# A change to a kernel

A Trainium2 kernel in Tile for eight cores. Each change is traced through the code before it is run; then its result is given, and at the end why.

## The inputs

From the reference program:

~~~python
D_MODEL = 1024
BATCH = 1
SEQ = 256
DEPTH = 2
D_MIX = D_MODEL
N_ATTN_HEADS = 8
HEAD_DIM = 64
D_ATTN = N_ATTN_HEADS * HEAD_DIM
D_LRU = D_MIX - D_ATTN
N_LRU_BLOCKS = 8
LRU_BLOCK = D_LRU // N_LRU_BLOCKS
CONV_WIDTH = 4
LRU_C = 8.0
DILATED_PATTERNS = ((128, 1), (512, 4), (2048, 16))
N_BUCKETS = 32
MAX_DISTANCE = 2048
D_IN = 3 * D_ATTN + 2 * D_LRU
D_FF_DENSE = 2816
N_EXPERTS = 8
TOP_K = 2
D_FF_EXPERT = 3584
N_DENSE = (DEPTH + 1) // 2
N_MOE = DEPTH // 2
DEEPNORM_ALPHA = (2.0 * DEPTH) ** 0.25
DEEPNORM_BETA = (8.0 * DEPTH) ** -0.25
LN_EPS = 1e-5
RMS_EPS = 1e-6
NEG_INF = -1e30
kernel_name = 'hybrid_rglru_dilated_attn_moe'
f32 = jnp.float32
_drawn_inputs = setup_float32
def setup_float32(seed: int = 0) -> dict:
    key = jax.random.key(0)
    ks = jax.random.split(key, 24)
    nrm = lambda k, shape, scale: jax.random.normal(k, shape, f32) * scale
    a0 = jax.random.uniform(ks[9], (DEPTH, D_LRU), f32, minval=0.9, maxval=0.999)
    s0 = a0 ** (1.0 / LRU_C)
    return {
        'x': nrm(ks[0], (BATCH, SEQ, D_MODEL), 1.0),
        'w_in': nrm(ks[1], (DEPTH, D_MODEL, D_IN), D_MODEL ** -0.5),
        'conv_w': nrm(ks[2], (DEPTH, CONV_WIDTH, 1, D_LRU), CONV_WIDTH ** -0.5),
        'conv_b': nrm(ks[3], (DEPTH, D_LRU), 0.01),
        'w_a': nrm(ks[4], (DEPTH, N_LRU_BLOCKS, LRU_BLOCK, LRU_BLOCK), LRU_BLOCK ** -0.5),
        'b_a': nrm(ks[5], (DEPTH, D_LRU), 0.01),
        'w_x': nrm(ks[6], (DEPTH, N_LRU_BLOCKS, LRU_BLOCK, LRU_BLOCK), LRU_BLOCK ** -0.5),
        'b_x': nrm(ks[7], (DEPTH, D_LRU), 0.01),
        'lru_lambda': jnp.log(s0) - jnp.log1p(-s0),
        'rel_bias': nrm(ks[8], (N_BUCKETS, N_ATTN_HEADS), 0.5),
        'g_attn': 1.0 + nrm(ks[10], (DEPTH, D_ATTN), 0.02),
        'g_lru': 1.0 + nrm(ks[11], (DEPTH, D_LRU), 0.02),
        'w_out': nrm(ks[12], (DEPTH, D_MIX, D_MODEL), D_MIX ** -0.5 * DEEPNORM_BETA),
        'ln1_g': 1.0 + nrm(ks[13], (DEPTH, D_MODEL), 0.02),
        'ln1_b': nrm(ks[14], (DEPTH, D_MODEL), 0.01),
        'ln2_g': 1.0 + nrm(ks[15], (DEPTH, D_MODEL), 0.02),
        'ln2_b': nrm(ks[16], (DEPTH, D_MODEL), 0.01),
        'ffn_w_gate': nrm(ks[17], (N_DENSE, D_MODEL, D_FF_DENSE), D_MODEL ** -0.5),
        'ffn_w_up': nrm(ks[18], (N_DENSE, D_MODEL, D_FF_DENSE), D_MODEL ** -0.5),
        'ffn_w_down': nrm(ks[19], (N_DENSE, D_FF_DENSE, D_MODEL), D_FF_DENSE ** -0.5 * DEEPNORM_BETA),
        'router_w': nrm(ks[20], (N_MOE, D_MODEL, N_EXPERTS), D_MODEL ** -0.5),
        'moe_w_gate': nrm(ks[21], (N_MOE, N_EXPERTS, D_MODEL, D_FF_EXPERT), D_MODEL ** -0.5),
        'moe_w_up': nrm(ks[22], (N_MOE, N_EXPERTS, D_MODEL, D_FF_EXPERT), D_MODEL ** -0.5),
        'moe_w_down': nrm(ks[23], (N_MOE, N_EXPERTS, D_FF_EXPERT, D_MODEL), D_FF_EXPERT ** -0.5 * DEEPNORM_BETA),
    }
def setup_float32(seed=0):
    import zlib
    import numpy as np
    out = dict(_drawn_inputs(seed))
    spreads = {}
    factors = {'b_a': 22.949, 'b_x': 8.0, 'g_attn': 6.386, 'g_lru': 11.953}
    for name, (base, spread) in spreads.items():
        noise = np.random.default_rng([zlib.crc32(name.encode()), seed]).standard_normal(out[name].shape)
        drawn = base * np.exp(spread * noise) if base else spread * noise
        out[name] = __import__('jax').numpy.asarray(drawn.astype(out[name].dtype))
    for name, factor in factors.items():
        out[name] = (out[name] * factor).astype(out[name].dtype)
    return out
def setup_inputs():
    return {k: jnp.asarray(v).astype(jnp.bfloat16) for k, v in setup_float32(0).items()}
~~~

## The kernel

This version passes the check below. Parts that the changes do not touch are left out, as marked.

~~~python
import numpy as np
import ml_dtypes
import concourse.bass as bass
from concourse import mybir
BF = mybir.dt.bfloat16
F32 = mybir.dt.float32
AF = mybir.ActivationFunctionType
OP = mybir.AluOpType
AX = mybir.AxisListType
M8 = ("core_a", "core_b", "hbm")
G = [list(range(8))]
ALPHA = 4.0 ** 0.25
FS = 352
ES = 448
def input_shard_spec():
    return {
        "conv_w": (None, None, None, M8),
        "conv_b": (None, M8),
        "w_a": (None, M8, None, None),
        "b_a": (None, M8),
        "w_x": (None, M8, None, None),
        "b_x": (None, M8),
# ... lines 23 to 32 left out
def _bucket(d):
    max_exact = 16
    dd = np.maximum(d, 1).astype(np.float32)
    large = max_exact + (np.log(dd / max_exact) / np.log(2048 / max_exact) * 16).astype(np.int32)
    large = np.minimum(large, 31)
    return np.where(d < max_exact, d, large).astype(np.int32)
def _consts():
    m = np.arange(384)
    d = 255 - m
    c = (((d >= 0) & (d <= 128)).astype(np.float64)
         + ((d >= 0) & (d % 4 == 0)) + ((d >= 0) & (d % 16 == 0)))
    ok = c > 0
    oh = np.zeros((32, 384), np.float32)
    b = _bucket(np.clip(d, 0, None))
    oh[b[ok], m[ok]] = 1.0
    lc = np.where(ok, np.log(np.maximum(c, 1)), -1e30).astype(np.float32)[None]
    bf = ml_dtypes.bfloat16
    big = np.zeros((128, 1024), np.float32)
    big[:, 0:128] = np.eye(128)
    big[:, 128:256] = 1 / 1024
    big[:, 256:384] = 1.0
    big[:, 384:512] = np.triu(np.ones((128, 128)), 1)
    big[0:32, 512:896] = oh
    big[:64, 896] = 1
    big[64:, 897] = 1
    big[0:16:2, 900:901] = 1
    return dict(big=big.astype(bf), lc=lc, anti=np.eye(128, dtype=np.float32)[::-1].copy(), sel=_sel().astype(bf))
def _sel():
    s = np.zeros((16, 256))
    s[0::2, :128] = 1 / 512
    s[1::2, 128:] = 1 / 512
    return s
def kernel(tc, ins, outs):
    nc = tc.nc
    V, S, P, T, SY = nc.vector, nc.scalar, nc.gpsimd, nc.tensor, nc.sync
    out = outs[0]
    cst = _consts()
    cd = {k: nc.inline_tensor(v, name="c_" + k) for k, v in cst.items()}
    dram = lambda t: t if isinstance(t, bass.AP) else t.ap()
    L = slice(64, 128)
    H = slice(0, 64)
    with tc.sbuf_pool(name="keep", bufs=1) as kp, \
            tc.tile_pool(name="slots", bufs=6) as sp, \
            tc.psum_pool(name="ps", bufs=1) as pp, \
            tc.tile_pool(name="dr", bufs=1, space=bass.MemoryType.DRAM) as dp:
        def bank(i, dt=F32):
            n = 512 if dt == F32 else 1024
            return pp.tile([128, n], dt, name=f"bk{i}", tag=f"b{i}")
        def tl(shape, dt, tag, bufs=1):
            return kp.tile(shape, dt, name=tag, tag=tag, bufs=bufs)
        def slot():
            return sp.tile([128, 11264], BF, name="slot", tag="slot")
        def big():
            return tl([128, 5120], BF, "big", 2)
        def coll(*pairs):
            with tc.collective(replica_groups=G, shared_outs=[o for o, _, _ in pairs], sems=len(pairs)) as cc:
                incs = [cc.remote_dma_broadcast_einops(o, i, remote_sem=m, **kw) for m, (o, i, kw) in zip(cc.sems, pairs)]
                for m, n, (o, _, _) in zip(cc.sems, incs, pairs):
                    cc.wait_inc(m, n, acquire=[o])
        def halves(fn):
            return fn(V, slice(0, 5)), fn(P, slice(5, 8))
        x_tok = tl([128, 2, 1024], BF, "xtok")
        SY.dma_start(out=x_tok[:], in_=ins["x"][0].rearrange("(a p) d -> p a d", p=128))
        pid = nc.partition_id()
        idt = kp.tile([128, 128], BF, name="idt")
        ident = idt[:]
        S.dma_start(out=ident, in_=dram(cd["big"])[:, 0:128])
        wz = kp.tile([128, 512], BF, name="wz")
        V.memset(wz[:], 0.0)
        def warmup(n, src=None, b=7):
            src = wz[:] if src is None else src
            t = bank(b)
            for _ in range(n):
                T.matmul(t[:, 0:src.free_size()], lhsT=wz[:, 0:128], rhs=src, start=True, stop=True)
        warmup(9)
        wt0 = big()
        sa_ = slot()
        sb_ = slot()
# ... lines 111 to 117 left out
        def after(d_, dep):
            if dep is not None:
                tc.add_manual_dep(d_.ins, dep.ins.name, mybir.DependencyInfo(mybir.DependencyClass.Sync, mybir.DependencyReason.DATA))
        def load_wi(l, dep=None):
            s_ = ins["w_in"][l].rearrange("(k p) (b c) -> p k b c", p=128, c=512)
            for n in (3, 4, 0, 1, 2):
                after(SY.dma_start(out=wi[l][n], in_=s_[:, :, n, bass.ds(pid * 64, 64)]), dep)
        def load_wo(l, dep=None):
            s_ = ins["w_out"][l].rearrange("(h r c) d -> h c r d", h=2, r=8)
            for h in range(2):
                after(SY.dma_start(out=wo[l][64 * h:64 * h + 64], in_=s_[h]), dep)
        load_wi(0)
        rb = kp.tile([32, 1], BF, name="rb")
        S.dma_start(out=rb[:], in_=ins["rel_bias"][:, :])
        prm = kp.tile([18, 128], BF, name="prm")
        V.memset(prm[:], 0.0)
        P.dma_start(out=prm[0:8, 0:64], in_=ins["conv_w"].rearrange("l k o c -> (l k o) c"))
        for j, k in enumerate(("conv_b", "b_a", "b_x", "lru_lambda")):
            P.dma_start(out=prm[8 + 2 * j:10 + 2 * j, 0:64], in_=ins[k][:, :])
        S.dma_start(out=prm[16:18, 0:64], in_=ins["g_attn"][:, bass.ds(pid * 64, 64)])
        S.dma_start(out=prm[16:18, 64:128], in_=ins["g_lru"][:, bass.ds(pid * 64, 64)])
        wax = []
        for l in range(2):
            w = kp.tile([64, 2, 64], BF, name=f"wax{l}")
            P.dma_start(out=w[:, 0, :], in_=ins["w_a"][l, 0])
            P.dma_start(out=w[:, 1, :], in_=ins["w_x"][l, 0])
            wax.append(w)
        lc = tl([1, 384], F32, "gl")
        S.dma_start(out=lc[:], in_=dram(cd["lc"]))
        cb_ = kp.tile([128, 896], BF, name="cb_")
        S.dma_start(out=cb_[:], in_=dram(cd["big"])[:, 128:1024])
        meanc, ones, tri = (cb_[:, i * 128:(i + 1) * 128] for i in range(3))
        ohc, ind = cb_[0:32, 384:768], cb_[:, 768:770]
        anti = kp.tile([128, 128], F32, name="anti")
        S.dma_start(out=anti[:], in_=dram(cd["anti"]))
        prl = kp.tile([64, 128], BF, name="prl")
        for j, k in enumerate(("ln1_g", "ln1_b", "ln2_g", "ln2_b")):
            P.dma_start(out=prl[16 * j:16 * j + 16, :], in_=ins[k].rearrange("l (r c) -> (l r) c", c=128))
        sel = kp.tile([16, 256], BF, name="sel")
        P.dma_start(out=sel[:], in_=dram(cd["sel"]))
        b6 = bank(6)
        T.matmul(b6[0:1, 0:384], lhsT=rb[:], rhs=ohc, start=True, stop=True)
        rr = tl([1, 384], F32, "av")
        V.tensor_tensor(out=rr[:], in0=b6[0:1, 0:384], in1=lc[:], op=OP.add)
        rrd = dp.tile([1, 384], F32, name="rrd")
        S.dma_start(out=rrd[:], in_=rr[:])
        tp = tl([128, 256], F32, "uc")
        ra = rrd[:]
        S.dma_start(out=tp[:], in_=bass.AP(ra.tensor, ra.offset, [[1, 128], [1, 256]]))
        rw = kp.tile([128, 8, 8], BF, name="rw")
        P.dma_start(out=rw[:], in_=ins["router_w"][0].rearrange("(k p) e -> p k e", p=128))
        fg = sa_[:, 0:2816].rearrange("p (k f) -> p k f", k=8)
        fu = sa_[:, 2816:5632].rearrange("p (k f) -> p k f", k=8)
        fd = sa_[:, 5632:8704].rearrange("p (k d) -> p k d", k=3)
        pieces = []
        def add_piece(dst, src_):
            pieces.append((dst, src_))
        for wt, nm in ((fg, "ffn_w_gate"), (fu, "ffn_w_up")):
            s_ = ins[nm][0].rearrange("(k p) f -> p k f", p=128)
            for k in (0, 4):
                add_piece(wt[:, k:k + 4], s_[:, k:k + 4])
# ... lines 179 to 181 left out
        def expert_pieces(e, t=None):
            t = t or slot()
            gu_ = t[:, 0:7168].rearrange("p (k f) -> p k f", k=8)
            dn = t[:, 7168:11264].rearrange("p (k d) -> p k d", k=4)
            wsl[e] = (gu_, dn, t)
            for m, nm in ((0, "moe_w_gate"), (448, "moe_w_up")):
                s_ = ins[nm][0, e].rearrange("(k p) f -> p k f", p=128)
                for k in (0, 4):
                    add_piece(gu_[:, k:k + 4, m:m + 448], s_[:, k:k + 4])
            s_ = ins["moe_w_down"][0, e]
            add_piece(dn[:, 0:2], s_[0:256].rearrange("(k p) d -> p k d", p=128))
            add_piece(dn[:, 2], s_[256:384])
            add_piece(dn[0:64, 3], s_[384:448])
            P.memset(dn[64:128, 3], 0.0)
        def issue(n, dep=None):
            for _ in range(min(n, len(pieces))):
                dst, s_ = pieces.pop(0)
                after(SY.dma_start(out=dst, in_=s_), dep)
        eps6 = kp.tile([128, 1], F32, name="eps6")
        V.memset(eps6[:], 1e-6)
        pr = kp.tile([128, 18], F32, name="pr")
        lnp = kp.tile([128, 64], F32, name="lnp")
        lru = kp.tile([128, 8, 2], F32, name="lru")
        warm = kp.tile([128, 2], F32, name="warm")
        gl2 = kp.tile([128, 2], F32, name="gl2")
        toep = kp.tile([128, 256], F32, name="toep")
        def params():
            pb = bank(7, BF)
            T.transpose(pb[:, 0:18], prm[:, :], ident[0:18, 0:18])
            V.tensor_copy(pr[:], pb[:, 0:18])
            pb = bank(5, BF)
            T.transpose(pb[:, 0:64], prl[:, :], ident[0:64, 0:64])
            V.tensor_copy(lnp[:], pb[:, 0:64])
            lam = pr[H, 14:16]
            V.tensor_scalar(out=lru[H, 3], in0=lam, scalar1=-1.0, scalar2=None, op0=OP.mult)
            V.tensor_tensor(out=lru[H, 4], in0=lru[H, 3], in1=lam, op=OP.min)
            S.activation(lru[H, 5], lru[H, 4], AF.Exp)
            S.activation(lru[H, 6], lru[H, 5], AF.Ln, bias=1.0)
            S.activation(warm[H, :], lru[H, 6], AF.Exp)
            V.scalar_tensor_tensor(out=lru[H, 7], in0=lru[H, 3], scalar=0.0, in1=lru[H, 6], op0=OP.max, op1=OP.add)
            V.tensor_scalar(out=lru[H, 0], in0=lru[H, 7], scalar1=-4.0, scalar2=None, op0=OP.mult)
            V.tensor_scalar(out=lru[H, 1], in0=pr[H, 10:12], scalar1=0.5, scalar2=None, op0=OP.mult)
            V.tensor_scalar(out=lru[H, 2], in0=pr[H, 12:14], scalar1=0.5, scalar2=None, op0=OP.mult)
            V.tensor_scalar(out=gl2[L, :], in0=pr[L, 16:18], scalar1=0.5, scalar2=None, op0=OP.mult)
            b6 = bank(6)
            tpm = T.matmul(b6[:, 0:256], lhsT=anti[:], rhs=tp[:], start=True, stop=True)
            V.tensor_copy(toep[:], b6[:, 0:256])
            return tpm
        xT0 = tl([128, 8, 256], BF, "xa", 2)
        for a in range(2):
            for h in range(2):
                b = bank(a * 2 + h, BF)
                for k in range(4):
                    T.transpose(b[:, k * 128:(k + 1) * 128], x_tok[:, a, (h * 4 + k) * 128:(h * 4 + k + 1) * 128], ident)
                (V.tensor_copy if h else S.copy)(xT0[:, h * 4:(h + 1) * 4, a * 128:(a + 1) * 128], b[:, 0:512].rearrange("p (k t) -> p k t", k=4))
        xo = tl([128, 8, 32], F32, "xn", 2)
        V.tensor_copy(xo[:], xT0[:, :, bass.ds(pid * 32, 32)])
        def layernorm(l, which, z):
            zs = tl([128, 8, 2, 32], BF, "zs")
            S.copy(zs[:, :, 0, :], z[:])
            halves(lambda E, k: E.tensor_tensor(out=zs[:, k, 1, :], in0=z[:, k], in1=z[:, k], op=OP.mult))
            b = bank(7)
            for k in range(8):
                T.matmul(b[:, 0:64], lhsT=meanc, rhs=zs[:, k].rearrange("p a t -> p (a t)"), start=(k == 0), stop=(k == 7))
            st = tl([128, 4, 32], F32, "st")
            V.tensor_copy(st[:, 0], b[:, 0:32])
            V.tensor_tensor(out=st[:, 2], in0=st[:, 0], in1=st[:, 0], op=OP.mult)
            V.scalar_tensor_tensor(out=st[:, 2], in0=b[:, 32:64], scalar=1e-5, in1=st[:, 2], op0=OP.add, op1=OP.subtract)
            S.activation(st[:, 3], st[:, 2], AF.Sqrt)
            o = 32 * which + 8 * l
            zg = tl([128, 8, 32], F32, "zg")
            n = lambda k: k.stop - k.start
            col = lambda t, k: t.to_broadcast([128, n(k), 32])
            gb = lambda o, k: lnp[:, o + k.start:o + k.stop].unsqueeze(2).to_broadcast([128, n(k), 32])
            halves(lambda E, k: E.tensor_tensor(out=z[:, k], in0=z[:, k], in1=col(st[:, 0:1], k), op=OP.subtract))
            halves(lambda E, k: E.tensor_tensor(out=zg[:, k], in0=z[:, k], in1=gb(o, k), op=OP.mult))
            V.reciprocal(st[:, 1], st[:, 3])
            halves(lambda E, k: E.tensor_tensor(out=zg[:, k], in0=zg[:, k], in1=col(st[:, 1:2], k), op=OP.mult))
            xb = tl([128, 8, 32], BF, "xb", 2)
            xd, _ = halves(lambda E, k: E.tensor_tensor(out=xb[:, k], in0=zg[:, k], in1=gb(o + 16, k), op=OP.add))
            xn = tl([128, 8, 32], F32, "xn", 2)
            halves(lambda E, k: E.tensor_tensor(out=xn[:, k], in0=zg[:, k], in1=gb(o + 16, k), op=OP.add))
            return xn, xb, zs[:].rearrange("p k a t -> p (k a t)"), xd
        def gather_x(xb):
            xa = tl([128, 8, 8, 32], BF, "xa", 2)
            coll((xa[:], xb[:], dict(repeat="R p k t -> S p k R t")))
            return xa
        def mixer(l, rhs, tok, xown, nstream):
            w = wi[l]
            ug, qk, vv = bank(0), bank(1), bank(2)
            first = None
            for (bk, blk) in ((ug, 5), (qk, 6)):
# ... lines 274 to 277 left out
                for k in range(8):
                    T.matmul(vv[:, a * 64:(a + 1) * 64], lhsT=tok(k, a), rhs=w[2][:, k, :], start=(k == 0), stop=(k == 7))
            if l == 0:
                issue(6, params())
            uc = tl([64, 256], F32, "uc")
            ub = tl([64, 256], BF, "ub")
            cw = lambda j: pr[H, 4 * l + j:4 * l + j + 1]
            S.activation(uc[:], ug[H, 0:256], AF.Identity, bias=pr[H, 8 + l:9 + l], scale=cw(3))
            for s in (1, 2):
                V.scalar_tensor_tensor(out=uc[:, s:256], in0=ug[H, 0:256 - s], scalar=cw(3 - s), in1=uc[:, s:256], op0=OP.mult, op1=OP.add)
            S.copy(ub[:, 0:3], uc[:, 0:3])
            V.scalar_tensor_tensor(out=ub[:, 3:256], in0=ug[H, 0:253], scalar=cw(0), in1=uc[:, 3:256], op0=OP.mult, op1=OP.add)
            ri = bank(4)
            T.matmul(ri[H, 0:256], lhsT=wax[l][:, 0, :], rhs=ub[:], start=True, stop=True)
            T.matmul(ri[H, 256:512], lhsT=wax[l][:, 1, :], rhs=ub[:], start=True, stop=True)
            gl = tl([128, 3, 256], F32, "gl")
            gp = ug[L, 0:256]
# ... lines 295 to 312 left out
            V.tensor_tensor(out=sm[:, 128:384], in0=sc[:, 128:384], in1=toep[:, :], op=OP.add)
            V.tensor_reduce(out=mx[:, 0:1], in_=sm[:, 0:128], axis=AX.X, op=OP.max, negate=True)
            V.tensor_reduce(out=mx[:, 1:2], in_=sm[:, 128:384], axis=AX.X, op=OP.max, negate=True)
            pe = tl([128, 384], BF, "pe")
            ls = tl([128, 2], F32, "ls")
            S.activation(th[:, 1], ri[H, 256:512], AF.Tanh, bias=lru[H, 2, l:l + 1], scale=0.5)
            P.tensor_tensor(out=av[H, 2], in0=av[H, 0], in1=av[H, 0], op=OP.mult)
            P.tensor_scalar(out=gl[L, 0], in0=gl[L, 0], scalar1=0.044715, scalar2=1.0, op0=OP.mult, op1=OP.add)
            V.tensor_tensor(out=gl[L, 0], in0=gl[L, 0], in1=gp, op=OP.mult)
            S.activation(gl[L, 1], gl[L, 0], AF.Tanh, scale=0.7978845608028654)
            S.activation(pe[:, 0:128], sm[:, 0:128], AF.Exp, bias=mx[:, 0:1], accum_out=ls[:, 0:1])
            last = S.activation(pe[:, 128:384], sm[:, 128:384], AF.Exp, bias=mx[:, 1:2], accum_out=ls[:, 1:2])
            S.activation(warm[0:64, 0:1], ls[0:64, 1:2], AF.Sqrt, scale=0.0)
            V.scalar_tensor_tensor(out=av[H, 2], in0=av[H, 2], scalar=1.0, in1=av[H, 1], op0=OP.add, op1=OP.mult)
            V.tensor_scalar(out=av[H, 2], in0=av[H, 2], scalar1=0.0, scalar2=-0.25, op0=OP.min, op1=OP.mult)
            V.scalar_tensor_tensor(out=av[H, 1], in0=th[:, 1], scalar=1.0, in1=ub[:], op0=OP.add, op1=OP.mult)
            S.activation(av[H, 2], av[H, 2], AF.Sqrt)
            rl = tl([128, 2], F32, "rl")
            V.reciprocal(rl[:], ls[:])
            V.tensor_copy(v[:], vv[:, 0:128].rearrange("p (a c) -> p a c", a=2))
            dg = tl([128, 2, 128], BF, "dg")
            for a in range(2):
                V.tensor_scalar(out=dg[:, a], in0=ident, scalar1=rl[:, a:a + 1], scalar2=None, op0=OP.mult)
            pt = bank(5)
            for j in range(3):
                T.matmul(pt[:, j * 128:(j + 1) * 128], lhsT=pe[:, j * 128:(j + 1) * 128], rhs=dg[:, min(j, 1)], start=True, stop=True)
            pts = tl([128, 384], BF, "pts")
            V.scalar_tensor_tensor(out=gl[L, 2], in0=gl[L, 1], scalar=1.0, in1=gp, op0=OP.add, op1=OP.mult)
            S.copy(pts[:], pt[:, 0:384])
            ob = bank(6)
            T.matmul(ob[0:64, 0:256], lhsT=v[:, 0, :], rhs=pts[:, 0:256], start=True, stop=False, skip_group_check=True)
            T.matmul(ob[0:64, 128:256], lhsT=v[:, 1, :], rhs=pts[:, 256:384], start=False, stop=True, skip_group_check=True)
            y = tl([128, 256], BF, "y")
            sq = tl([128, 256], BF, "sq")
# ... lines 347 to 389 left out
            halves(lambda E, k: E.tensor_tensor(out=z2[:, k], in0=ma[:, k, 1], in1=row(1, k), op=OP.mult))
            halves(lambda E, k: E.tensor_tensor(out=z[:, k], in0=z[:, k], in1=xs[:, k], op=OP.add))
            halves(lambda E, k: E.tensor_tensor(out=z[:, k], in0=z[:, k], in1=z2[:, k], op=OP.add))
            return layernorm(l, 0, z)
        for e in range(4):
            expert_pieces(e)
        rhs0 = lambda k: xT0[:, k, :]
        tok0 = lambda k, a: xT0[:, k, a * 128:(a + 1) * 128]
        load_wo(0)
        xn, xb, zs, xd = mixer(0, rhs0, tok0, xo, (2, 4))
        load_wi(1, xd)
        load_wo(1, xd)
        issue(4)
        xa = gather_x(xb)
        warmup(10, zs)
        h = tl([128, 3, 256], BF, "sm")
        FT = [(0, 128), (128, 128), (256, 96)]
        first = None
        fb = [bank(i) for i in range(3)]
        th = tl([128, 3, 256], F32, "gl")
        for m, wt in enumerate((fg, fu)):
            for i, (f0, fn) in enumerate(FT):
# ... lines 412 to 420 left out
        yT = big()[:, 0:2048].rearrange("p (s d t) -> p s d t", s=8, d=8)
        yb = [bank(3 + d) for d in range(4)]
        for i, (f0, fn) in enumerate(FT):
            for d in range(8):
                T.matmul(yb[d // 2][:, (d % 2) * 256:(d % 2 + 1) * 256], lhsT=fd[0:fn, i, d * 128:(d + 1) * 128], rhs=h[0:fn, i],
                         start=(i == 0 and d % 2 == 0), stop=(i == 2), skip_group_check=True)
        for d in range(4):
            lo = (V.tensor_copy if d % 2 else S.copy)(yT[:, :, 2 * d:2 * d + 2, :].rearrange("p s d t -> p d s t"), yb[d][:, 0:512].rearrange("p (d s t) -> p d s t", d=2, s=8))
        yr = big()[:, 0:2048].rearrange("p (r f) -> p r f", r=8)
        expert_pieces(4)
        issue(4, lo)
        coll((yr, yT.rearrange("p s d t -> p s (d t)"), dict(rearrange="R p S f -> S p R f")))
        xs = tl([128, 8, 32], F32, "xs")
        S.mul(xs[:], xn[:], ALPHA)
        b = bank(0)
        first = None
        for r_ in range(8):
            mm = T.matmul(b[:, 0:256], lhsT=ident, rhs=yr[:, r_, :], start=(r_ == 0), stop=(r_ == 7))
            first = first or mm
        z = tl([128, 8, 32], F32, "z")
        V.scalar_tensor_tensor(out=z[:].rearrange("p k t -> p (k t)"), in0=b[:, 0:256], scalar=0.5, in1=xs[:].rearrange("p k t -> p (k t)"), op0=OP.mult, op1=OP.add)
        xn, xb, zs, xd = layernorm(0, 1, z)
        S.activation(warm[0:64, 0:1], xb[0:64, 0, 0:1], AF.Exp, scale=0.0)
        issue(8, xd)
        xa = gather_x(xb)
# ... lines 446 to 449 left out
        otok = tl([32, 1024], BF, "otok")
        def to_tokens(dst, xb):
            bs = [bank(0, BF), bank(1, BF)]
            for k in range(8):
                T.transpose(bs[k // 4][0:32, (k % 4) * 128:(k % 4 + 1) * 128], xb[:, k, :], ident)
            V.tensor_copy(dst[:, 0:512], bs[0][0:32, 0:512])
            S.copy(dst[:, 512:1024], bs[1][0:32, 0:512])
        to_tokens(otok, xb)
        rwf = kp.tile([128, 8, 8], F32, name="rwf")
# ... lines 459 to 462 left out
        lg = kp.tile([32, 8], F32, name="lg")
        V.tensor_copy(lg[:], lb[0:32, 0:8])
        t8 = kp.tile([32, 8], F32, name="t8")
        ex = kp.tile([32, 8], F32, name="ex")
        rt1 = kp.tile([32, 16], BF, name="rt1")
        den = kp.tile([32, 2], F32, name="den")
        zz = kp.tile([32, 8], F32, name="zz")
        V.memset(zz[:], 0.0)
        V.max(t8[:], lg[:])
        sl = kp.tile([32, 8], F32, name="sl")
        V.tensor_scalar(out=sl[:], in0=lg[:], scalar1=t8[:, 1:2], scalar2=None, op0=OP.is_ge)
        V.tensor_copy(rt1[:, 0:8], sl[:])
        cs = kp.tile([32, 8], F32, name="cs")
        V.tensor_tensor_scan(cs[:], sl[:], zz[:], 0.0, OP.add, OP.add)
        V.tensor_tensor(out=rt1[:, 8:16], in0=cs[:], in1=sl[:], op=OP.subtract)
        xg = tl([128, 2, 1024], BF, "xtok")
        rt = kp.tile([128, 2, 16], BF, name="rt")
        tok_pat = dict(repeat="R (a t) d -> S (R t) a d", sizes=dict(a=2))
        coll((xg[:], otok[:], tok_pat), (rt[:], rt1[:], tok_pat))
        MB = [bank(i) for i in range(4)]
        for _ in range(3):
            for t in MB:
                T.matmul(t[:], lhsT=wz[:, 0:128], rhs=zs, start=True, stop=True)
        V.tensor_scalar(out=den[:, 1:2], in0=t8[:, 0:1], scalar1=-1.0, scalar2=None, op0=OP.mult)
        S.activation(ex[:], lg[:], AF.Exp, bias=den[:, 1:2])
        V.tensor_tensor(out=ex[:], in0=ex[:], in1=sl[:], op=OP.mult)
        V.tensor_reduce(out=den[:, 0:1], in_=ex[:], axis=AX.X, op=OP.add)
        V.reciprocal(den[:, 0:1], den[:, 0:1])
        cm1 = kp.tile([32, 8], BF, name="cm1")
        lo = V.tensor_scalar(out=cm1[:], in0=ex[:], scalar1=den[:, 0:1], scalar2=None, op0=OP.mult)
        S.activation(warm[0:32, 0:1], ex[:, 0:1], AF.Silu, scale=0.0)
        rc = kp.tile([128, 2, 8], BF, name="rc")
# ... lines 495 to 502 left out
        ci = kp.tile([1, 32], mybir.dt.int32, name="ci")
# ... lines 504 to 506 left out
        T.matmul(pos, lhsT=tri, rhs=rt[:, :, 0:8], start=True, stop=False, skip_group_check=True)
# ... lines 508 to 510 left out
        ps1 = kp.tile([128, 2, 8], F32, name="ps1")
        V.scalar_tensor_tensor(out=ps1[:], in0=pos, scalar=1.0, in1=rt[:, :, 0:8], op0=OP.add, op1=OP.mult)
        p8 = kp.tile([128, 2, 8], F32, name="p8")
# ... lines 514 to 517 left out
        xsel = big()[:].rearrange("p (k j) -> p k j", k=8)
        P.memset(xsel[:, :, 512:640], 0.0)
        def onehot(c0, c1, engines):
            for a in range(2):
                engines[a].tensor_scalar(out=pt_[:, a, c0:c1], in0=iota[:, c0:c1], scalar1=p8[:, a, 0:1], scalar2=None, op0=OP.is_equal)
                V.scalar_tensor_tensor(out=pm[:, a, c0:c1], in0=iota[:, c0:c1], scalar=p8[:, a, 1:2], in1=pt_[:, a, c0:c1], op0=OP.is_equal, op1=OP.add)
        def gather(c):
            for hh in range(2):
                b = MB[4 + 2 * (c % 2) + hh]
                for k in range(4):
                    for a in range(2):
                        T.matmul(b[:, k * 128:(k + 1) * 128], lhsT=xg[:, a, (hh * 4 + k) * 128:(hh * 4 + k + 1) * 128], rhs=pm[:, a, c * 128:(c + 1) * 128], start=(a == 0), stop=(a == 1))
                (V.tensor_copy if hh else S.copy)(xsel[:, hh * 4:hh * 4 + 4, c * 128:(c + 1) * 128], b[:, 0:512].rearrange("p (k j) -> p k j", k=4))
        onehot(0, 128, (V, V))
        MB += [bank(i) for i in range(4, 8)]
        gather(0)
        onehot(128, 512, (P, P))
        gather(1)
        yT = big()[:].rearrange("p (k j) -> p k j", k=8)
        cf = kp.tile([1, 32], F32, name="cf")
        P.tensor_copy(cf[:, 0:16], ci[:, 0:16])
        P.tensor_scalar(out=cf[:, 16:24], in0=cf[:, 0:8], scalar1=-128.0, scalar2=None, op0=OP.add)
        P.tensor_tensor(out=cf[:, 16:24], in0=cf[:, 16:24], in1=cf[:, 8:16], op=OP.add)
        P.tensor_scalar(out=cf[:, 16:24], in0=cf[:, 16:24], scalar1=0.0, scalar2=None, op0=OP.max)
        V.tensor_reduce(out=cf[:, 24:25], in_=cf[:, 0:8], axis=AX.X, op=OP.max)
        ci2 = kp.tile([1, 32], mybir.dt.int32, name="ci2")
        P.tensor_copy(ci2[:, 0:25], cf[:, 0:25])
        ENG = [mybir.EngineType.PE, mybir.EngineType.Activation, mybir.EngineType.DVE]
        ENGD = ENG + [mybir.EngineType.SP, mybir.EngineType.Pool]
        def val(i, mx=512, engines=ENG):
            return nc.values_load(ci2[0:1, i:i + 1], engines=engines, min_val=0, max_val=mx)
        def start(e):
            if e in (0, 8):
                return 64 * e
            return nc.values_load(ci[0:1, 8 + e:9 + e], engines=ENG, min_val=0, max_val=512,
                                  skip_runtime_bounds_check_because="a start is a sum of 0/1 selections, two for each of 256 tokens")
        par = [0]
        hes = [kp.tile([128, 4, 128], BF, name=f"he{i}") for i in range(2)]
        for t in hes:
            P.memset(t[64:128, 3], 0.0)
        def cols(win, n):
            return slice(win, win + n) if isinstance(win, int) else bass.ds(win, n)
        def sized(n, body):
            if n is None:
                body(128)
                return
            with tc.If(n > 64) as c:
                body(128)
            with c.Else():
                body(64)
        def up(e, win, n=None):
            gu_, dn, _ = wsl[e]
            o = par[0] % 2
            par[0] += 1
            g, u = MB[2 * o], MB[2 * o + 1]
            def body(w):
                for i in range(7):
                    t, c = (g, i) if i < 4 else (u, i - 4)
                    for k in range(8):
                        T.matmul(t[:, c * 128:c * 128 + w], lhsT=gu_[:, k, i * 128:(i + 1) * 128], rhs=xsel[:, k, cols(win, w)], start=(k == 0), stop=(k == 7))
            sized(n, body)
            sg = tl([128, 4, 128], F32, "xa", 2)
            he = hes[o]
            g = g[:].rearrange("p (i n) -> p i n", i=4)
            u = u[:].rearrange("p (i n) -> p i n", i=4)
            S.activation(sg[:, 0:3], g[:, 0:3], AF.Silu)
            S.activation(sg[0:64, 3], g[0:64, 3], AF.Silu)
            V.tensor_tensor(out=he[0:64, 0], in0=sg[0:64, 0], in1=g[64:128, 3], op=OP.mult)
            V.tensor_tensor(out=he[64:128, 0:3], in0=sg[64:128, 0:3], in1=u[0:64, 0:3], op=OP.mult)
            V.tensor_tensor(out=he[0:64, 1:4], in0=sg[0:64, 1:4], in1=u[64:128, 0:3], op=OP.mult)
            return he, o
        def down(e, win, n, he, o):
            gu_, dn, _ = wsl[e]
            bs = MB[4 + 2 * o:6 + 2 * o]
            def body(w):
                for d in range(8):
                    for i in range(4):
                        T.matmul(bs[d // 4][:, d % 4 * 128:d % 4 * 128 + w], lhsT=dn[:, i, d * 128:(d + 1) * 128], rhs=he[:, i, 0:w], start=(i == 0), stop=(i == 3))
            sized(n, body)
            for hh in range(2):
                (V.tensor_copy if hh else S.copy)(yT[:, hh * 4:hh * 4 + 4, cols(win, 128)], bs[hh][:].rearrange("p (k j) -> p k j", k=4))
        def overflow(flag):
            with tc.If(flag > 128, preferred_fallthrough_block=False):
                for e in (2, 3, 4, 5, 6, 7, 0, 1):
                    n = val(e, engines=ENGD)
                    with tc.If(n > 128, preferred_fallthrough_block=False):
                        if e < 2:
                            expert_pieces(e, wsl[2 + e][2])
                            issue(40)
                        win = val(16 + e, 384)
                        down(e, win, None, *up(e, win))
        prev = None
        for e in range(8):
            win, nxt = (start(0), start(1)) if e == 0 else (nxt, start(e + 1))
            n = nxt - win
            cur = (e, win, n) + up(e, win, n)
            if e == 0:
                gather(2)
                gather(3)
            if prev is not None:
                down(*prev)
            prev = cur
            if e in (1, 2):
                expert_pieces(5 + e)
                issue(40)
            if e == 2:
                eq = kp.tile([128, 4, 8], F32, name="eq")
                cw_ = kp.tile([128, 4], F32, name="cw_")
                wcm = tl([128, 2, 1024], BF, "av")
                wm = wcm[:, 0].rearrange("p (a j) -> p a j", a=2)
                cm = wcm[:, 1].rearrange("p (j t) -> p j t", j=4)
                for a in range(2):
                    for s in range(2):
                        i = a * 2 + s
                        V.scalar_tensor_tensor(out=eq[:, i], in0=ps1[:, a], scalar=p8[:, a, s:s + 1], in1=rc[:, a], op0=OP.is_equal, op1=OP.mult)
                        V.tensor_reduce(out=cw_[:, i:i + 1], in_=eq[:, i], axis=AX.X, op=OP.add)
                    V.tensor_scalar(out=pt_[:, a], in0=iota[:], scalar1=p8[:, a, 0:1], scalar2=cw_[:, 2 * a:2 * a + 1], op0=OP.is_equal, op1=OP.mult)
                    V.tensor_scalar(out=wm[:, a], in0=iota[:], scalar1=p8[:, a, 1:2], scalar2=cw_[:, 2 * a + 1:2 * a + 2], op0=OP.is_equal, op1=OP.mult)
                    P.tensor_tensor(out=wm[:, a], in0=wm[:, a], in1=pt_[:, a], op=OP.add)
                for a in range(2):
                    b = MB[4 + 2 * (par[0] % 2) + a]
                    for j in range(4):
                        T.matmul(b[:, j * 128:(j + 1) * 128], lhsT=wm[:, a, j * 128:(j + 1) * 128], rhs=ident, start=True, stop=True)
                    V.tensor_copy(cm[:, :, a * 128:(a + 1) * 128], b[:].rearrange("p (j t) -> p j t", j=4))
        down(*prev)
        overflow(val(24, engines=ENGD))
        S.activation(warm[0:64, 0:1], yT[0:64, 0, 0:1], AF.Sqrt, scale=0.0)
        yr = big()[:, 0:4096].rearrange("p (r j) -> p r j", r=8)
        coll(*[(yr[:, :, c:c + 256], yT[:, :, c:c + 256], dict(rearrange="R p S f -> S p R f")) for c in (0, 256)])
        warmup(1, yT[:, 0, 0:512], b=1)
        b = bank(0)
        ys = tl([128, 4, 128], BF, "uc")
        for j in range(4):
            for r_ in range(8):
                T.matmul(b[:, j * 128:(j + 1) * 128], lhsT=yr[:, r_, j * 128:(j + 1) * 128], rhs=ident, start=(r_ == 0), stop=(r_ == 7))
        V.tensor_copy(ys[:], b[:, 0:512].rearrange("p (j d) -> p j d", j=4))
        b = bank(1)
        for j in range(4):
            T.matmul(b[:, 0:256], lhsT=ys[:, j], rhs=cm[:, j], start=(j == 0), stop=(j == 3))
        ft = kp.tile([128, 8, 2, 16], BF, name="ft")
        V.tensor_copy(ft[:].rearrange("p s a t -> p a s t"), b[:, 0:256].rearrange("p (a s t) -> p a s t", a=2, s=8))
        fa = kp.tile([128, 8, 32], BF, name="fa")
        coll((fa[:], ft[:].rearrange("p s a t -> p s (a t)"), dict(rearrange="R p S f -> S p R f")))
        z = tl([128, 8, 32], F32, "z")
        V.scalar_tensor_tensor(out=z[:], in0=xn[:], scalar=ALPHA, in1=fa[:], op0=OP.mult, op1=OP.add)
# ... lines 663 to 667 left out
        SY.dma_start(out=out[0].rearrange("(r p) d -> p r d", r=8), in_=oa)
~~~

## The check

Each version is built for the chip and then run in the instruction-level simulator with its race detector on. The run must end, and the outputs must be finite and agree with the reference within bounds. A version can fail by a data race, a semaphore race, a deadlock, NaN or inf, wrong values, a read of memory that it has not written, or a refusal by the build. The simulator fills memory that was never written with NaN and refuses most reads of bytes that still belong to an earlier tile. Tile gives a tile its slot at its first write; tiles of one tag take their slots in the order in which the code first writes them, while other ready work may be reordered; a deadlock over slots is found when the kernel is built. The race detector takes semaphore waits and drains, with what follows from them, as order. Queue order serves between TensorE's matmuls and transposes, except in the row-tile case below; on another engine it does not order a compute instruction's write after an earlier compute instruction's read, whatever the distance. It also counts as data races, when nothing orders them, two engines on one PSUM bank and 32-partition quadrant, reads included; two matmuls from different row tiles of one tiling mode into one bank and quadrant; and two Pool instructions in which different Q7 cores both read or both write the same 16 partitions, the cores being counted from each operand's start partition. A wait on an engine's compute instruction covers its earlier compute instructions. Most reads of SBUF or PSUM bytes last written under another tensor's name are refused, padding included.

## Change 1, to the kernel above

~~~diff
--- before.py
+++ after.py
@@ -53,10 +53,12 @@
     big[:, 256:384] = 1.0
     big[:, 384:512] = np.triu(np.ones((128, 128)), 1)
     big[0:32, 512:896] = oh
+    hi = lc.astype(bf).astype(np.float32)
+    big[32, 512:896] = hi
+    big[33, 512:896] = lc - hi
     big[:64, 896] = 1
     big[64:, 897] = 1
-    big[0:16:2, 900:901] = 1
-    return dict(big=big.astype(bf), lc=lc, anti=np.eye(128, dtype=np.float32)[::-1].copy(), sel=_sel().astype(bf))
+    return dict(big=big.astype(bf), sel=_sel().astype(bf))
 def _sel():
     s = np.zeros((16, 256))
     s[0::2, :128] = 1 / 512
@@ -94,9 +96,10 @@
         x_tok = tl([128, 2, 1024], BF, "xtok")
         SY.dma_start(out=x_tok[:], in_=ins["x"][0].rearrange("(a p) d -> p a d", p=128))
         pid = nc.partition_id()
-        idt = kp.tile([128, 128], BF, name="idt")
-        ident = idt[:]
-        S.dma_start(out=ident, in_=dram(cd["big"])[:, 0:128])
+        cb_ = kp.tile([128, 1024], BF, name="cb_")
+        S.dma_start(out=cb_[:], in_=dram(cd["big"]))
+        ident, meanc, ones, tri = (cb_[:, i * 128:(i + 1) * 128] for i in range(4))
+        ohc, ind = cb_[0:34, 512:896], cb_[:, 896:898]
         wz = kp.tile([128, 512], BF, name="wz")
         V.memset(wz[:], 0.0)
         def warmup(n, src=None, b=7):
@@ -127,8 +130,9 @@
             for h in range(2):
                 after(SY.dma_start(out=wo[l][64 * h:64 * h + 64], in_=s_[h]), dep)
         load_wi(0)
-        rb = kp.tile([32, 1], BF, name="rb")
-        S.dma_start(out=rb[:], in_=ins["rel_bias"][:, :])
+        rb = kp.tile([34, 1], BF, name="rb")
+        V.memset(rb[:], 1.0)
+        S.dma_start(out=rb[0:32], in_=ins["rel_bias"][:, :])
         prm = kp.tile([18, 128], BF, name="prm")
         V.memset(prm[:], 0.0)
         P.dma_start(out=prm[0:8, 0:64], in_=ins["conv_w"].rearrange("l k o c -> (l k o) c"))
@@ -142,14 +146,6 @@
             P.dma_start(out=w[:, 0, :], in_=ins["w_a"][l, 0])
             P.dma_start(out=w[:, 1, :], in_=ins["w_x"][l, 0])
             wax.append(w)
-        lc = tl([1, 384], F32, "gl")
-        S.dma_start(out=lc[:], in_=dram(cd["lc"]))
-        cb_ = kp.tile([128, 896], BF, name="cb_")
-        S.dma_start(out=cb_[:], in_=dram(cd["big"])[:, 128:1024])
-        meanc, ones, tri = (cb_[:, i * 128:(i + 1) * 128] for i in range(3))
-        ohc, ind = cb_[0:32, 384:768], cb_[:, 768:770]
-        anti = kp.tile([128, 128], F32, name="anti")
-        S.dma_start(out=anti[:], in_=dram(cd["anti"]))
         prl = kp.tile([64, 128], BF, name="prl")
         for j, k in enumerate(("ln1_g", "ln1_b", "ln2_g", "ln2_b")):
             P.dma_start(out=prl[16 * j:16 * j + 16, :], in_=ins[k].rearrange("l (r c) -> (l r) c", c=128))
@@ -158,12 +154,12 @@
         b6 = bank(6)
         T.matmul(b6[0:1, 0:384], lhsT=rb[:], rhs=ohc, start=True, stop=True)
         rr = tl([1, 384], F32, "av")
-        V.tensor_tensor(out=rr[:], in0=b6[0:1, 0:384], in1=lc[:], op=OP.add)
+        V.tensor_copy(rr[:], b6[0:1, 0:384])
         rrd = dp.tile([1, 384], F32, name="rrd")
-        S.dma_start(out=rrd[:], in_=rr[:])
-        tp = tl([128, 256], F32, "uc")
+        SY.dma_start(out=rrd[:], in_=rr[:])
+        toep = kp.tile([128, 256], F32, name="toep")
         ra = rrd[:]
-        S.dma_start(out=tp[:], in_=bass.AP(ra.tensor, ra.offset, [[1, 128], [1, 256]]))
+        tpd = SY.dma_start(out=toep[:], in_=bass.AP(ra.tensor, ra.offset + 127, [[-1, 128], [1, 256]]))
         rw = kp.tile([128, 8, 8], BF, name="rw")
         P.dma_start(out=rw[:], in_=ins["router_w"][0].rearrange("(k p) e -> p k e", p=128))
         fg = sa_[:, 0:2816].rearrange("p (k f) -> p k f", k=8)
@@ -204,7 +200,6 @@
         lru = kp.tile([128, 8, 2], F32, name="lru")
         warm = kp.tile([128, 2], F32, name="warm")
         gl2 = kp.tile([128, 2], F32, name="gl2")
-        toep = kp.tile([128, 256], F32, name="toep")
         def params():
             pb = bank(7, BF)
             T.transpose(pb[:, 0:18], prm[:, :], ident[0:18, 0:18])
@@ -223,17 +218,13 @@
             V.tensor_scalar(out=lru[H, 1], in0=pr[H, 10:12], scalar1=0.5, scalar2=None, op0=OP.mult)
             V.tensor_scalar(out=lru[H, 2], in0=pr[H, 12:14], scalar1=0.5, scalar2=None, op0=OP.mult)
             V.tensor_scalar(out=gl2[L, :], in0=pr[L, 16:18], scalar1=0.5, scalar2=None, op0=OP.mult)
-            b6 = bank(6)
-            tpm = T.matmul(b6[:, 0:256], lhsT=anti[:], rhs=tp[:], start=True, stop=True)
-            V.tensor_copy(toep[:], b6[:, 0:256])
-            return tpm
         xT0 = tl([128, 8, 256], BF, "xa", 2)
         for a in range(2):
             for h in range(2):
                 b = bank(a * 2 + h, BF)
                 for k in range(4):
                     T.transpose(b[:, k * 128:(k + 1) * 128], x_tok[:, a, (h * 4 + k) * 128:(h * 4 + k + 1) * 128], ident)
-                (V.tensor_copy if h else S.copy)(xT0[:, h * 4:(h + 1) * 4, a * 128:(a + 1) * 128], b[:, 0:512].rearrange("p (k t) -> p k t", k=4))
+                (S.copy if (a, h) == (0, 0) else V.tensor_copy)(xT0[:, h * 4:(h + 1) * 4, a * 128:(a + 1) * 128], b[:, 0:512].rearrange("p (k t) -> p k t", k=4))
         xo = tl([128, 8, 32], F32, "xn", 2)
         V.tensor_copy(xo[:], xT0[:, :, bass.ds(pid * 32, 32)])
         def layernorm(l, which, z):
@@ -278,7 +269,7 @@
                 for k in range(8):
                     T.matmul(vv[:, a * 64:(a + 1) * 64], lhsT=tok(k, a), rhs=w[2][:, k, :], start=(k == 0), stop=(k == 7))
             if l == 0:
-                issue(6, params())
+                params()
             uc = tl([64, 256], F32, "uc")
             ub = tl([64, 256], BF, "ub")
             cw = lambda j: pr[H, 4 * l + j:4 * l + j + 1]
@@ -322,7 +313,7 @@
             S.activation(gl[L, 1], gl[L, 0], AF.Tanh, scale=0.7978845608028654)
             S.activation(pe[:, 0:128], sm[:, 0:128], AF.Exp, bias=mx[:, 0:1], accum_out=ls[:, 0:1])
             last = S.activation(pe[:, 128:384], sm[:, 128:384], AF.Exp, bias=mx[:, 1:2], accum_out=ls[:, 1:2])
-            S.activation(warm[0:64, 0:1], ls[0:64, 1:2], AF.Sqrt, scale=0.0)
+            S.activation(warm[L, 0:1], gl[L, 1, 0:1], AF.Sqrt, scale=0.0, bias=ls[L, 1:2])
             V.scalar_tensor_tensor(out=av[H, 2], in0=av[H, 2], scalar=1.0, in1=av[H, 1], op0=OP.add, op1=OP.mult)
             V.tensor_scalar(out=av[H, 2], in0=av[H, 2], scalar1=0.0, scalar2=-0.25, op0=OP.min, op1=OP.mult)
             V.scalar_tensor_tensor(out=av[H, 1], in0=th[:, 1], scalar=1.0, in1=ub[:], op0=OP.add, op1=OP.mult)
@@ -330,7 +321,7 @@
             rl = tl([128, 2], F32, "rl")
             V.reciprocal(rl[:], ls[:])
             V.tensor_copy(v[:], vv[:, 0:128].rearrange("p (a c) -> p a c", a=2))
-            dg = tl([128, 2, 128], BF, "dg")
+            dg = tl([128, 2, 128], BF, "q")
             for a in range(2):
                 V.tensor_scalar(out=dg[:, a], in0=ident, scalar1=rl[:, a:a + 1], scalar2=None, op0=OP.mult)
             pt = bank(5)
@@ -396,6 +387,7 @@
         rhs0 = lambda k: xT0[:, k, :]
         tok0 = lambda k, a: xT0[:, k, a * 128:(a + 1) * 128]
         load_wo(0)
+        issue(6)
         xn, xb, zs, xd = mixer(0, rhs0, tok0, xo, (2, 4))
         load_wi(1, xd)
         load_wo(1, xd)
@@ -430,6 +422,7 @@
         expert_pieces(4)
         issue(4, lo)
         coll((yr, yT.rearrange("p s d t -> p s (d t)"), dict(rearrange="R p S f -> S p R f")))
+        warmup(8, yT[:, 7].rearrange("p d t -> p (d t)"))
         xs = tl([128, 8, 32], F32, "xs")
         S.mul(xs[:], xn[:], ALPHA)
         b = bank(0)
@@ -528,11 +521,12 @@
                     for a in range(2):
                         T.matmul(b[:, k * 128:(k + 1) * 128], lhsT=xg[:, a, (hh * 4 + k) * 128:(hh * 4 + k + 1) * 128], rhs=pm[:, a, c * 128:(c + 1) * 128], start=(a == 0), stop=(a == 1))
                 (V.tensor_copy if hh else S.copy)(xsel[:, hh * 4:hh * 4 + 4, c * 128:(c + 1) * 128], b[:, 0:512].rearrange("p (k j) -> p k j", k=4))
+        for _ in range(4):
+            T.matmul(MB[3][:], lhsT=wz[:, 0:128], rhs=xg[:, 0, 0:512], start=True, stop=True)
         onehot(0, 128, (V, V))
         MB += [bank(i) for i in range(4, 8)]
         gather(0)
         onehot(128, 512, (P, P))
-        gather(1)
         yT = big()[:].rearrange("p (k j) -> p k j", k=8)
         cf = kp.tile([1, 32], F32, name="cf")
         P.tensor_copy(cf[:, 0:16], ci[:, 0:16])
@@ -549,10 +543,10 @@
         def start(e):
             if e in (0, 8):
                 return 64 * e
-            return nc.values_load(ci[0:1, 8 + e:9 + e], engines=ENG, min_val=0, max_val=512,
+            return nc.values_load(ci[0:1, 8 + e:9 + e], engines=ENG + [mybir.EngineType.Pool], min_val=0, max_val=512,
                                   skip_runtime_bounds_check_because="a start is a sum of 0/1 selections, two for each of 256 tokens")
         par = [0]
-        hes = [kp.tile([128, 4, 128], BF, name=f"he{i}") for i in range(2)]
+        hes = [kp.tile([128, 4, 128], BF, name=f"he{i}") for i in range(3)]
         for t in hes:
             P.memset(t[64:128, 3], 0.0)
         def cols(win, n):
@@ -567,14 +561,19 @@
                 body(64)
         def up(e, win, n=None):
             gu_, dn, _ = wsl[e]
-            o = par[0] % 2
+            o = par[0] % 3
             par[0] += 1
             g, u = MB[2 * o], MB[2 * o + 1]
+            if e == 0:
+                xw = xsel[:, :, 0:128]
+            else:
+                xw = tl([128, 8, 128], BF, ("gl", "otok")[par[0] % 2])
+                P.tensor_copy(xw[:], xsel[:, :, cols(win, 128)])
             def body(w):
                 for i in range(7):
                     t, c = (g, i) if i < 4 else (u, i - 4)
                     for k in range(8):
-                        T.matmul(t[:, c * 128:c * 128 + w], lhsT=gu_[:, k, i * 128:(i + 1) * 128], rhs=xsel[:, k, cols(win, w)], start=(k == 0), stop=(k == 7))
+                        T.matmul(t[:, c * 128:c * 128 + w], lhsT=gu_[:, k, i * 128:(i + 1) * 128], rhs=xw[:, k, 0:w], start=(k == 0), stop=(k == 7))
             sized(n, body)
             sg = tl([128, 4, 128], F32, "xa", 2)
             he = hes[o]
@@ -585,17 +584,17 @@
             V.tensor_tensor(out=he[0:64, 0], in0=sg[0:64, 0], in1=g[64:128, 3], op=OP.mult)
             V.tensor_tensor(out=he[64:128, 0:3], in0=sg[64:128, 0:3], in1=u[0:64, 0:3], op=OP.mult)
             V.tensor_tensor(out=he[0:64, 1:4], in0=sg[0:64, 1:4], in1=u[64:128, 0:3], op=OP.mult)
-            return he, o
-        def down(e, win, n, he, o):
+            return (he,)
+        def down(e, win, n, he):
             gu_, dn, _ = wsl[e]
-            bs = MB[4 + 2 * o:6 + 2 * o]
+            bs = MB[6:8]
             def body(w):
                 for d in range(8):
                     for i in range(4):
                         T.matmul(bs[d // 4][:, d % 4 * 128:d % 4 * 128 + w], lhsT=dn[:, i, d * 128:(d + 1) * 128], rhs=he[:, i, 0:w], start=(i == 0), stop=(i == 3))
             sized(n, body)
             for hh in range(2):
-                (V.tensor_copy if hh else S.copy)(yT[:, hh * 4:hh * 4 + 4, cols(win, 128)], bs[hh][:].rearrange("p (k j) -> p k j", k=4))
+                S.copy(yT[:, hh * 4:hh * 4 + 4, cols(win, 128)], bs[hh][:].rearrange("p (k j) -> p k j", k=4))
         def overflow(flag):
             with tc.If(flag > 128, preferred_fallthrough_block=False):
                 for e in (2, 3, 4, 5, 6, 7, 0, 1):
@@ -604,19 +603,19 @@
                         if e < 2:
                             expert_pieces(e, wsl[2 + e][2])
                             issue(40)
-                        win = val(16 + e, 384)
+                        win = val(16 + e, 384, ENG + [mybir.EngineType.Pool])
                         down(e, win, None, *up(e, win))
-        prev = None
+        prev = []
         for e in range(8):
             win, nxt = (start(0), start(1)) if e == 0 else (nxt, start(e + 1))
             n = nxt - win
             cur = (e, win, n) + up(e, win, n)
             if e == 0:
-                gather(2)
-                gather(3)
-            if prev is not None:
-                down(*prev)
-            prev = cur
+                for c in range(1, 4):
+                    gather(c)
+            prev.append(cur)
+            if e >= 2:
+                down(*prev.pop(0))
             if e in (1, 2):
                 expert_pieces(5 + e)
                 issue(40)
@@ -635,11 +634,12 @@
                     V.tensor_scalar(out=wm[:, a], in0=iota[:], scalar1=p8[:, a, 1:2], scalar2=cw_[:, 2 * a + 1:2 * a + 2], op0=OP.is_equal, op1=OP.mult)
                     P.tensor_tensor(out=wm[:, a], in0=wm[:, a], in1=pt_[:, a], op=OP.add)
                 for a in range(2):
-                    b = MB[4 + 2 * (par[0] % 2) + a]
+                    b = MB[6 + a]
                     for j in range(4):
                         T.matmul(b[:, j * 128:(j + 1) * 128], lhsT=wm[:, a, j * 128:(j + 1) * 128], rhs=ident, start=True, stop=True)
                     V.tensor_copy(cm[:, :, a * 128:(a + 1) * 128], b[:].rearrange("p (j t) -> p j t", j=4))
-        down(*prev)
+        for c in prev:
+            down(*c)
         overflow(val(24, engines=ENGD))
         S.activation(warm[0:64, 0:1], yT[0:64, 0, 0:1], AF.Sqrt, scale=0.0)
         yr = big()[:, 0:4096].rearrange("p (r j) -> p r j", r=8)
~~~

### Trace

1. The diff in order.
- `_consts`: `big` rows 32 and 33, columns 512:896, get `hi` and `lc - hi`; column 900, `lc` and `anti` go.
- One `cb_` [128,1024] replaces `idt` and the 896-wide `cb_`.
- `rb` becomes 34 rows, memset to 1.0, then a DMA into rows 0:32.
- `rr` is a plain copy of `b6`; `toep` is filled by DMA from `rrd` with a negative row step; tiles `lc`, `anti`, `tp` go.
- `params()` loses its matmul on bank 6; three of the four `xT0` copies go to V.
- The sqrt warm-up reads `gl` and `ls` on partitions 64:128; `dg` takes tag "q".
- `issue(6)` moves before mixer 0 without a dependency.
- Warm-up matmuls: 8 on bank 7 reading `yT`, 4 on `MB[3]` reading `xg`.
- `gather(1)` moves behind `up(0)`; `start` and the overflow `win` also load on Pool.
- `hes` has 3 tiles; `up` rotates over banks 0 to 5 and reads `xw` (tags "gl", "otok"); `down` uses `MB[6:8]`, with S copies only, two experts late.

2. Constants. `lc` has shape (1,384) and is assigned to a 384-wide row; numpy drops the leading 1. `bf` is set before `hi`. The matmul contracts 34 rows: 32 bias rows against `oh`, then 1·hi + 1·lo. For a masked column that is about -1e30, finite. `ind` at 896:898 and `tri` at 384:512 still match their columns. Whether a left-out line used column 900 cannot be seen.

3. `rb` is written by memset on 34 rows, then by DMA on 32. Tile tracks both writes, and the matmul waits for both. Rows 32 and 33 keep 1.0. Closed.

4. Is `toep` the same matrix? Before: `tp[p,j] = rr[p+j]`, and `anti` gave row m = `rr[127-m+j]`. Now the offset is 127 with row step -1: row 0 reads 127..382, row 63 reads 64..319, row 127 reads 0..255. The values are equal and inside 384. The read must follow the write of `rrd`. Both go through the tile `rrd`, and even an extent taken naively from the steps overlaps the write of 0:384, so the completion wait is made. Queue order on SP would not suffice, as the Trainium skill's "DMA: Bandwidth & Descriptors" states; the semaphore does. `toep` is first read in the mixer.

5. The sqrt warm-up computes sqrt(0·gl + ls) on 64 partitions. `gl[L, 1]` is written by the Tanh just before, and `ls` by both Exp accumulations, which are positive. All operands start at 64. `dg` under "q" is written after the softmax; where `q` is last read is partly left out, but the scores precede `sm`, hence `dg`. Space: `anti` -512, `dg` -512 and `idt` -256 against `cb_` +256 and `hes` +1024 per partition: growth about 0.

6. `issue(6)` writes pieces into `sa_`, columns below 8704. Lines 111 to 117 are left out, so what else uses `sa_` cannot be seen. The dropped dependency was extra; the tile's own dependencies remain. The warm-up on `yT[:, 7]` has 256 columns of a fully written tile, and bank 7 holds 512. The four matmuls on `MB[3]` overwrite whatever was there; `ps1` and `p8` are in SBUF.

7. `up` by hand. e=0: o=0, banks 0,1, static columns 0:128 from `gather(0)`. e=1: o=1, banks 2,3, par becomes 2, tag "gl"; gathers 1,2,3 precede it, so a window anywhere in 0:640 is written (512:640 by memset). e=2: o=2, banks 4,5, "otok". e=3: o=0, "gl" again, free once `up(1)`'s matmuls finish. e=7: par was 7, o=1, "gl". `xw` is 2048 bytes; "gl" has 3072 and "otok" 2048. Pool reads only SBUF, and its register exists because `start` and the overflow `val` now list Pool; e=0 needs none.
Does a later line read `otok`? Lines 663 to 667 are left out. `to_tokens` takes its destination as an argument, and no printed line reads `otok` after the collective.

8. Stale halves. With n ≤ 64, only 64 columns per group are written, yet Silu reads 128. Banks 0 to 3 were filled whole by the `MB` warm-ups, banks 4,5 by `gather(2)`, and 6,7 by gathers 1 and 3, all finite. `down` copies 128 columns at `win`; expert e+1's copy starts at the next start and comes later on S. Columns beyond 512 are not sent. The order of `down` is still 0..7.

9. `he` rotation. `down(0)` runs at e=2 and reads `hes[0]`; `up(3)` rewrites it at e=3. `down(1)` at e=3 precedes `up(4)`. All three tiles have rows 64:128 of block 3 zeroed. `down(6)` and `down(7)` follow the loop. At e=2, `MB[6]` and `MB[7]` are reused for `cm` after `down(0)`; Tile orders PE against V and S by bank.

10. Slots of `sp`, six of them. Experts 0 to 3 take four, and 4 and 5 take those of `sa_` and `sb_` in time. `expert_pieces(6)` at e=1 needs expert 0's slot, whose last reader is `down(0)`. Before, `down(0)` stood above it; now it stands at e=2, below `up(2)`. Its first write is `P.memset(dn[64:128, 3], 0.0)` or a SP load. Does it block `down(0)`? `down(0)` needs `he0`, banks 6,7 and expert 0's weights; none comes from expert 6. `up(2)` needs a Pool copy written after that memset in the code, but not dependent on it. Tile may place other ready work ahead of a write that lacks a slot: the Pool copy, `up(2)` and `down(0)` go first, then expert 6 takes the slot.

11. Likewise at e=2: expert 7 waits for `down(1)`, written at e=3, which needs `he1`, banks 6,7 and expert 1. `up(6)` is the first reader of expert 6, so no cycle of data exists. The matmuls sit in `tc.If` units. A unit is scheduled whole; that alone does not forbid moving an outside memset behind it. If the builder refused that movement, this would be a slot deadlock at build. This is the weakest place.

12. Overflow: par is 8 at entry, so o=2 and "otok" for its first expert; `down` receives `(he,)`, which matches its new signature. Experts 0 and 1 reload into tiles 2 and 3 after those experts are served. `yr` waits for `xsel`'s release, behind the overflow.

13. Weighing. Values in the main loop, bounds and bank use agree. The riskiest new access is the first write of expert 6's tile before `down(0)` in the code, closed by `down(*prev.pop(0))` not depending on it and being free to go ahead. A deadlock there is the first alternative, then a hidden use of `otok`. The forecast is a pass, with real doubt on the slot order.

Verdict before the run: it passes the check (chance of passing: 62 in 100).

### Result

The version was refused by the build.

~~~text
ValueError: I-168: neuron-cc cannot compile the DMA traced at kernel.py:190. Its source access pattern on rrd_165 is [[-1, 128], [1, 256]] ([step, count] in elements, after Bass reshaped it to match the other side), starting at element 127. Dim 0 has a step of -1, and only a later dim may step backwards through DRAM. Issue one DMA for each step of dim 0, or copy in forward order and reorder afterwards (a matmul with a flipped identity reverses the partitions of finite values).
~~~

## Trying a fix

The message refuses the source of the DMA traced at kernel.py:190: `[[-1, 128], [1, 256]]` on `rrd`, starting at element 127. Change 1 wrote it in the `tpd` line, so that `toep[p, j]` is `rr[127 - p + j]` without the flipping matmul. The values are right, but dim 0, the 128 rows, steps by -1, and only a later dim may step backwards through DRAM. This repair is to supply the same diagonals with a forward row step and no flip. If `rrd` holds 128 rows of 384, each equal to `rr`, element `127 + 383 * p + j` is row p, column `127 - p + j`, from 0 to 382. Repeating `rb` over 128 columns lets the same bias matmul make those rows. A reversed last dim would also be forward in dim 0, but leaves one descriptor per element.

~~~diff
--- before.py
+++ after.py
@@ -153,12 +153,14 @@
         P.dma_start(out=sel[:], in_=dram(cd["sel"]))
         b6 = bank(6)
-        T.matmul(b6[0:1, 0:384], lhsT=rb[:], rhs=ohc, start=True, stop=True)
-        rr = tl([1, 384], F32, "av")
-        V.tensor_copy(rr[:], b6[0:1, 0:384])
-        rrd = dp.tile([1, 384], F32, name="rrd")
+        rbb = tl([34, 128], BF, "y")
+        V.tensor_copy(rbb[:], rb[:].to_broadcast([34, 128]))
+        T.matmul(b6[:, 0:384], lhsT=rbb[:], rhs=ohc, start=True, stop=True)
+        rr = tl([128, 384], F32, "av")
+        V.tensor_copy(rr[:], b6[:, 0:384])
+        rrd = dp.tile([128, 384], F32, name="rrd")
         SY.dma_start(out=rrd[:], in_=rr[:])
         toep = kp.tile([128, 256], F32, name="toep")
         ra = rrd[:]
-        tpd = SY.dma_start(out=toep[:], in_=bass.AP(ra.tensor, ra.offset + 127, [[-1, 128], [1, 256]]))
+        tpd = SY.dma_start(out=toep[:], in_=bass.AP(ra.tensor, ra.offset + 127, [[383, 128], [1, 256]]))
         rw = kp.tile([128, 8, 8], BF, name="rw")
         P.dma_start(out=rw[:], in_=ins["router_w"][0].rearrange("(k p) e -> p k e", p=128))
~~~

Both source steps are now positive, and the last element read is 127 + 127 * 383 + 255 = 49023, inside 49152. Tile still orders the read after the write through `rrd`. `rbb` borrows tag "y" and `rr` stays in "av", whose printed later tiles are larger, so SBUF should not grow. The bank holds 384 columns. The main doubt is what the refusal hid: the slot wait of experts 6 and 7, written before the `down` that frees it. Chance of passing: 66 in 100.

The patched version passed the check.

The run confirms that the read with row step 383 builds and that the values and order hold in the check; the patched version was not run on a chip. The patch cures the fault for the check, adds no order beyond the tile's own, and keeps `toep` free of a flip. It gives up the short row: `rrd` now takes 128 copies, and `rbb` costs one more Vector copy. No other printed line shows a backward step.

## Why change 1 failed

The deciding rule is the builder's and comes from the message: a DRAM source may step backwards in a later dim, but not in dim 0. The addresses were never at fault. Before the change the lines kept to the rule because `tp` was read with `[[1, 128], [1, 256]]`, forward in both dims, and the reversal was left to the `anti` matmul.

On a chip. The build refuses this version, so no program exists and nothing reaches a chip.

The trace in hindsight. Step 4 went wrong. It quotes the access ("offset is 127 with row step -1"), proves the values equal and inside 384, orders the read behind the write of `rrd`, and closes. It assumed without checking that the builder accepts a negative step in dim 0 of a DRAM source. Legality of the access was not asked, only its contents and its order.

The printed code gave a hint: the kernel before the change read `rrd` forward and spent the tile `anti` and a matmul on the reversal. That hints at a restriction but does not state one; the exact rule needs knowledge of the builder's checks.

Steps 11 and 13 rank the slot order of experts 6 and 7 as the weakest place, after step 10 argues it for expert 6. The patched version keeps those lines and passes, so no slot deadlock exists there. Its pass also covers the banks, the `he` rotation and the `xw` tiles, which the patch leaves alone. The counts in steps 5, 7 and 8 that bear on these hold.

To carry over. When a change gives a DMA a hand-built pattern on DRAM, for instance to replace a flip by matmul, check the sign of the step in dim 0 as well as the values, bounds and order. A build may refuse a backward step there even when every address is in range.
